# A change to a kernel

A Trainium2 kernel in raw Bass. Each change is traced through the code before it is run; then its result is given, and at the end why.

## The inputs

From the reference program:

~~~python
D_MODEL = 2048
BATCH = 1
SEQ = 256
DEPTH = 1
N_BRANCH = 4
MIX_W = D_MODEL // 4
POOL_GROUPS = 4
POOL_WINDOWS = (2, 4, 8, 16)
POOL_GC = MIX_W // POOL_GROUPS
POOL_OUT = D_MODEL // POOL_GROUPS
CONF_W = MIX_W
CONF_KERNEL = 31
SC_W = MIX_W
SC_KERNEL = 3
FN_GROUPS = 4
FN_GC = MIX_W // FN_GROUPS
OFF_A = 0
OFF_B = OFF_A + MIX_W
OFF_C = OFF_B + 2 * CONF_W
OFF_D = OFF_C + 3 * SC_W
OFF_G = OFF_D + MIX_W
N_IN = OFF_G + N_BRANCH * D_MODEL
N_GROUPS = 4
EXPERTS_PER_GROUP = 8
N_EXPERTS = N_GROUPS * EXPERTS_PER_GROUP
TOP_K = 2
D_EXPERT = D_MODEL // 4
EXPERT_BLOCK = 128
EPS = 1e-6
kernel_name = "hybrid_pool_conformer_shortconv_fnet_hmoe_adaln"
_drawn_inputs = setup_inputs
def setup_inputs(seed: int = 0) -> dict:
    key = jax.random.key(seed)
    ks = iter(jax.random.split(key, 32))
    L, D = DEPTH, D_MODEL
    def nrm(shape, scale):
        return jax.random.normal(next(ks), shape, jnp.float32) * scale
    return {
        "x": nrm((BATCH, SEQ, D), 1.0),
        "c": nrm((BATCH, D), 1.0),
        "ada_w": nrm((L, D, 6 * D), 0.5 * D ** -0.5),
        "ada_b": nrm((L, 6 * D), 0.01),
        "norm1_g": 1.0 + nrm((L, D), 0.02),
        "w_in": nrm((L, D, N_IN), D ** -0.5),
        "pool_w": nrm((L, POOL_GROUPS, POOL_GC, POOL_OUT), POOL_GC ** -0.5),
        "pool_scale": 1.0 + nrm((L, D), 0.02),
        "conf_dw_w": nrm((L, CONF_KERNEL, CONF_W), CONF_KERNEL ** -0.5),
        "conf_dw_b": nrm((L, CONF_W), 0.01),
        "conf_ln_g": 1.0 + nrm((L, CONF_W), 0.02),
        "conf_ln_b": nrm((L, CONF_W), 0.01),
        "conf_w_out": nrm((L, CONF_W, D), CONF_W ** -0.5),
        "sc_conv_w": nrm((L, SC_KERNEL, SC_W), SC_KERNEL ** -0.5),
        "sc_w_out": nrm((L, SC_W, D), SC_W ** -0.5),
        "fnet_w_out": nrm((L, MIX_W, D), MIX_W ** -0.5),
        "w_o": nrm((L, D, D), D ** -0.5),
        "norm2_g": 1.0 + nrm((L, D), 0.02),
        "rg_w": nrm((L, D, N_GROUPS), D ** -0.5),
        "rg_b": nrm((L, N_GROUPS), 0.01),
        "re_w": nrm((L, D, N_EXPERTS), D ** -0.5),
        "re_b": nrm((L, N_EXPERTS), 0.01),
        "exp_w1": nrm((L, N_EXPERTS, D, D_EXPERT), D ** -0.5),
        "exp_w3": nrm((L, N_EXPERTS, D, D_EXPERT), D ** -0.5),
        "exp_w2": nrm((L, N_EXPERTS, D_EXPERT, D), D_EXPERT ** -0.5),
        "final_g": 1.0 + nrm((D,), 0.02),
    }
def setup_inputs(seed=0):
    import zlib
    import numpy as np
    out = dict(_drawn_inputs(seed))
    spreads = {}
    factors = {'pool_scale': 16.62,
     'conf_dw_b': 8.0,
     'conf_ln_g': 21.099,
     'conf_ln_b': 34.809,
     'rg_b': 22.033,
     're_b': 30.777,
     'final_g': 7.459,
     'norm2_g': 4.314}
    for name, (base, spread) in spreads.items():
        noise = np.random.default_rng([zlib.crc32(name.encode()), seed]).standard_normal(out[name].shape)
        drawn = base * np.exp(spread * noise) if base else spread * noise
        out[name] = __import__('jax').numpy.asarray(drawn.astype(out[name].dtype))
    for name, factor in factors.items():
        out[name] = (out[name] * factor).astype(out[name].dtype)
    return out
~~~

## The kernel

This version passes the check below. Parts that the changes do not touch are left out, as marked.

~~~python
from contextlib import ExitStack
import concourse.bass as bass
from concourse import mybir
F32 = mybir.dt.float32
F32R = mybir.dt.float32r
BF16 = mybir.dt.bfloat16
I32 = mybir.dt.int32
ALU = mybir.AluOpType
ACT = mybir.ActivationFunctionType
AX_X = mybir.AxisListType.X
P = 128
D = 2048
S = 256
KT = D // P
TT = S // P
MIX = D // 4
MT = MIX // P
N_BRANCH = 4
GROUPS, PER_GROUP = 4, 8
NE = GROUPS * PER_GROUP
F = D // 4
FT = F // P
CONF_K, SC_K = 31, 3
EPS = 1e-6
POOL_WINDOWS = (2, 4, 8, 16)
OFF_A, OFF_B, OFF_C, OFF_D, OFF_G = 0, MIX, 3 * MIX, 6 * MIX, 7 * MIX
SLOT = 4096
N_SLOT = 7
W_SLOTS = 4
BW = 4
ADA = 5
H_HI = 6
AHEAD = 3
GATE_PIECES = KT // 2
ADA_FIRST = 3
HEAD = 5
ORDER = [[3, 0, 4, 1, 2]] * 3 + [[3, 0, 1, 4, 2]]
PART = MIX
NWIN = 64
MAXWIN = S // NWIN
HALF = KT // 2
CHUNKS = 8
PAIRS = S * 2
PADDED = PAIRS + NWIN
MAXPASS = NE + (PAIRS - 1) // (NWIN + 1)
NPT = MAXPASS + 1
C_N1, C_ADA, C_N2 = 0, 16, 112
C_PS, C_DWB, C_LNG, C_LNB, C_SCW = 128, 144, 148, 152, 156
C_DW = 168
C_C = C_DW + CONF_K * MT
N_COL = C_C + KT
SH1, SC1, GT1, SH2, SC2, GT2 = range(6)
K_ID, K_ONE, K_TRI, K_IO8 = 0, 128, 256, 384
K_II, K_IDX, K_PASS = 400, 464, 465
K_IO = K_PASS + MAXPASS
K_W = K_IO + NWIN
K_EPS = K_W + 3 * MAXWIN
# ... lines 58 to 63 stand in the diff
    with ExitStack() as ctx:
        def sb(name, shape, dt=F32):
            return ctx.enter_context(nc.sbuf_tensor(name, shape, dt))
        def sem(name):
            return ctx.enter_context(nc.semaphore(name))
        base = (nc.sbuf_base + 31) // 32 * 32
        ring = sb("ring", [P, N_SLOT, SLOT])
        r_h = sb("r_h", [P, KT * S])
        r_b = sb("r_b", [P, KT * S])
        r_m = sb("r_m", [P, 4096 + 2048 + 2176 + 2048])
        r_c = sb("r_c", [P, N_MIXC])
        keep = sb("keep", [P, N_KEEP])
        col = sb("col", [P, N_COL])
        mod = sb("mod", [P, 6, KT])
        scale1 = sb("scale1", [P, KT])
        scale2 = sb("scale2", [P, KT])
        ccol = col[:, C_C:C_C + KT]
        stat = sb("stat", [P, 32])
        def slot(s):
            return ring[:, s, :]
        hT = r_h[:, :].rearrange("p (c t) -> p c t", c=KT)
        x1 = r_h[:, :].rearrange("p (t d) -> p t d", t=TT)
        brT = r_b[:, :].rearrange("p (b c t) -> p b c t", b=N_BRANCH, c=MT)
        merged = r_m[:, 0:4096].rearrange("p (j t d) -> p j t d", j=4, t=TT)
        x_in = r_m[:, 0:4096].rearrange("p (t d) -> p t d", t=TT)
        x1T = r_m[:, 0:4096].rearrange("p (c t) -> p c t", c=KT)
        x1_k = x1.rearrange("p t (c q j) -> p t c j q", c=4, j=4)
        tmp = [r_m[:, 4096:5120], r_m[:, 5120:6144]]
        gt1row = ring[:, 5, 2048:4096]
        vpad = r_m[:, 6144:6144 + MT * (S + CONF_K - 1)].rearrange("p (c t) -> p c t", c=MT)
        o = 6144 + MT * (S + CONF_K - 1)
        cxpad = r_m[:, o:o + MT * (S + SC_K - 1)].rearrange("p (c t) -> p c t", c=MT)
        pq = r_m[:, 6144:6144 + 2048].rearrange("p (q n) -> p q n", q=4)
        acc = r_m[:, 8320:8320 + 2048]
        iota = r_m[:, 8320:8320 + 512]
        e0 = 9216
        pair_win = r_m[:, 10048:10304].rearrange("p (t m j) -> p t m j", t=TT, m=2)
        tok_win = r_m[:, 8880:9008].rearrange("p (t j) -> p t j", t=TT)
        tok_w = stat[:, 28:30]
        tok_last = stat[:, 30:32]
        pass_n = r_m[:, 8832:8832 + MAXPASS]
        fgrow = r_m[:, 1024:3072]
        gt2row = r_m[:, 6144:7168].rearrange("p (b n) -> p b n", b=2)
        diag2 = r_m[:, 4096:6144].rearrange("p (c k) -> p c k", c=KT)
        selw = r_m[:, 7168:7168 + TT * PADDED].rearrange("p (t j) -> p t j", t=TT)
        selw2 = r_m[:, 4096:4096 + TT * PAIRS].rearrange("p (t j) -> p t j", t=TT)
        rw = r_m[:, 7168:7168 + KT * 36].rearrange("p (c n) -> p c n", c=KT)
        silu_sb = r_m[:, e0 + 576:e0 + 832]
        rws = r_m[:, e0:e0 + KT * NWIN].rearrange("p (c n) -> p c n", c=KT)
        pool_c = r_c[:, 0:2048].rearrange("p (s q t) -> p s q t", s=TT, q=4)
        dftp = r_c[:, 2048:3072].rearrange("p (s n) -> p s n", s=TT)
        dftc = r_c[:, 3072:3328]
# ... lines 116 to 123 stand in the diff
            return r_b[:, (i - 10) * 2048:(i - 9) * 2048]
        h_hi = at("h_hi", [P, KT, S], F32R, H_HI * SLOT * 4)
        h_lo = at("h_lo", [P, KT, S], F32R, N_SLOT * SLOT * 4)
        g_lo = at("g_lo", [P, W_SLOTS, SLOT], F32R, 0)
        mix_hi = at("mix_hi", [P, 3, 1024], F32R, 188928)
        pad_hi = at("pad_hi", [P, 1024], F32R, 172032)
        m_hi_a, m_hi_b = (at(f"m_hi_{i}", [P, KT // 2, S], F32R, i * SLOT * 4) for i in (5, 6))
        m_lo = at("m_lo", [P, KT, S], F32R, 147456)
        g_hi = [mix_hi[:, 0, :], mix_hi[:, 1, :], mix_hi[:, 2, :], pad_hi[:, :]]
        xe = ring[:, 5, 0:KT * NWIN].rearrange("p (c n) -> p c n", c=KT)
# ... lines 134 to 140 stand in the diff
        sel_e = r_c[:, 576:640].bitcast(BF16).rearrange("p (t n) -> p t n", t=TT)
        hid = r_c[:, 1664:1920].rearrange("p (f n) -> p f n", f=FT)
        xs = r_c[:, 2176:2688].rearrange("p (c n) -> p c n", c=HALF)
        junk = r_m[:, 7168:8192]
        lgT = r_c[:, 1920:2176].rearrange("p (t q) -> p t q", t=TT)
        minus = r_c[:, 3072:3136].bitcast(BF16)
        root_diag = [r_c[:, 3136:3264], r_c[:, 2816:2944]]
        h_sb = r_m[:, e0:e0 + 512]
        squares = r_b[:, 0:2048]
        ident, ones, tri = keep[:, 0:128], keep[:, 128:256], keep[:, 256:384]
        io8 = keep[:, 384:400].rearrange("p (t e) -> p t e", t=TT)
        late = r_m[:, 0:2 * MIX * TT].rearrange("p (u n) -> p u n", u=2)
        mean = r_m[:, 2048:2304]
        z = r_m[:, 3072:4096].rearrange("p (c t) -> p c t", c=MT)
        def head_ada(i):
            return (slot(5), slot(6), r_b[:, :])[i % ADA_FIRST].rearrange("p (k v n) -> p k v n", k=4, v=2)
        def used(part, n):
            return HEAD * part + ORDER[part].index(n) + 1
        def ada_count(i):
            return 32 * sum(j % ADA_FIRST == i % ADA_FIRST and j % 4 != 3 and j > 0 for j in range(i + 1))
        def head_w(i):
            return ring[:, i // 2, (i % 2) * 2048:(i % 2 + 1) * 2048].rearrange("p (k n) -> p k n", k=4)
        def head_acc(part):
            return acc[:, part % 2 * 2 * PART:(part % 2 + 1) * 2 * PART].rearrange("p (v n) -> p v n", v=2)
        lg = sb("lg", [P, TT, 36])
        lrow = sb("lrow", [1, 36])
        ra = sb("ra", [P, TT, 4, PER_GROUP])
        m12 = sb("m12", [P, 2, TT, 4, PER_GROUP])
        cst = sb("cst", [P, 36])
        cst_k = sb("cst_k", [P, 36])
        r8 = sb("r8", [P, TT, 7, PER_GROUP])
        rs = sb("rs", [P, 16, TT])
        ct = sb("ct", [32, 2, P])
        stp = sb("stp", [P, NE])
        etab = sb("etab", [1, NPT], I32)
        otab = sb("otab", [1, NPT + 1], I32)
        ntab = sb("ntab", [1, 4], I32)
        ec = sb("ec", [32, 16])
        eh = sb("eh", [32, 4, MAXPASS])
        ps = ctx.enter_context(nc.psum_tensor("ps", [P, 8, 512], F32))
        def tiles(b, n=2):
            return ps[:, b:b + n, :].rearrange("p b (h t) -> p (b h) t", t=S)
# ... lines 183 to 220 left out
        ln_sum = sem("ln_sum")
        ln_step = sem("ln_step")
        sc_done = sem("sc_done")
        conf_ready = sem("conf_ready")
        pool_done = sem("pool_done")
        pool_ready = sem("pool_ready")
        dft_done = sem("dft_done")
        dft_saved = sem("dft_saved")
        chain_v = sem("chain_v")
        chain_a = sem("chain_a")
        inv_ready = sem("inv_ready")
        root_done = sem("root_done")
        row_done = sem("row_done")
        row_saved = sem("row_saved")
        x_again = sem("x_again")
        iota_in = sem("iota_in")
        wo_done = sem("wo_done")
        x1_ready = sem("x1_ready")
        rw_scaled = sem("rw_scaled")
        x1_turned = sem("x1_turned")
        x1T_ready = sem("x1T_ready")
        x1T_copied = sem("x1T_copied")
        diag_ready = sem("diag_ready")
        cst_done = sem("cst_done")
        logitT_done = sem("logitT_done")
        logitT_saved = sem("logitT_saved")
        logit_done = sem("logit_done")
        root_square = sem("root_square")
        warm_up = sem("warm_up")
        r_exp = sem("r_exp")
        r_ask = sem("r_ask")
        mask_ready = sem("mask_ready")
        pos_done = sem("pos_done")
        cnt_ready = sem("cnt_ready")
        all_sel = sem("all_sel")
        start_done = sem("start_done")
        table_ready = sem("table_ready")
        selw_ready = sem("selw_ready")
        diag2_ready = sem("diag2_ready")
        gt2_row = sem("gt2_row")
        gt2_saved = sem("gt2_saved")
        pass_n_ready = sem("pass_n_ready")
# ... lines 263 to 269 stand in the diff
        sel_ready = sem("sel_ready")
        gathered = sem("gathered")
        xe_step = sem("xe_step")
        xe_ready = sem("xe_ready")
        h_saved = sem("h_saved")
        turned = sem("turned")
# ... lines 276 to 282 stand in the diff
        added = sem("added")
        hi_ready = sem("hi_ready")
        rest_one = sem("rest_one")
        mid_ready = sem("mid_ready")
        rest_two = sem("rest_two")
        lo_ready = sem("lo_ready")
        sel_full = sem("sel_full")
        col_done = sem("col_done")
        pass_hot = sem("pass_hot")
        pass_done = sem("pass_done")
        comb_done = sem("comb_done")
        sq_done = sem("sq_done")
        fin_ready = sem("fin_ready")
        fg_in = sem("fg_in")
        half_done = sem("half_done")
        tail_comb = sem("tail_comb")
        tail_added = sem("tail_added")
        out_done = sem("out_done")
        acc_step = sem("acc_step")
        merge_step = sem("merge_step")
        reduced = sem("reduced")
        ada_v = ada_w.rearrange("(k p) n -> p k n", p=P)
        ada_kp = ada_w.rearrange("(k p) n -> k p n", p=P)
        win_v = w_in.rearrange("(k p) n -> p k n", p=P)
        wo_v = w_o.rearrange("(k p) n -> p k n", p=P)
        br_v = branch_w.rearrange("b (k p) n -> b p k n", p=P)
        x_v = x.rearrange("(t p) d -> p t d", p=P)
        out_v = out.rearrange("(t p) d -> p t d", p=P)
        e2_v = exp_w2.rearrange("e (p f) n -> e p f n", p=P)
        UNIT_COLS = [OFF_B + MIX, OFF_B, OFF_C + MIX, OFF_C + 2 * MIX, OFF_C, OFF_D, OFF_A]
        N_UNIT = len(UNIT_COLS)
        Q_UNIT = 4
        G0 = Q_UNIT + 2 * (N_UNIT - HEAD)
        ADA0 = 64
        ADA1 = ADA0
        ADA2 = ADA1 + 48
        WO0 = G0 + N_BRANCH * 8
        UNITS = N_UNIT + 16
        END = 8
        TILE_AT = [[(0, 2, 4, END)] * 4, [(4, END), (0, 2, 3, 4, END), (0, 2, 3, 4, END), (0, 2, 4, END)],
                   [(4, END), (0, 2, 3, 4, END), (0, 2, 3, 4, END), (0, 2, 4, END)],
                   [(END,), (0, 2, 3, 4, END), (0, 2, 3, 4, END), (0, 2, 3, 4, END)]]
        TILE_ISSUE = [(0, 2, 4, 6, 8, 10, 12, 14, 16), (0, 2, 3, 5, 8, 10, 13, 15, 16),
                      (0, 2, 3, 5, 8, 10, 13, 15, 16), (0, 2, 2, 4, 7, 9, 12, 14, 16)]
        def tile_buffer(g, k):
            if g < N_BRANCH - 1:
                return slot(ADA)[:, k % 2 * D:(k % 2 + 1) * D]
            return r_b[:, 1024:3072] if k % 2 else slot(ADA)[:, 2048:4096]
# ... lines 331 to 338 left out
        def _(sp):
            def load_head(part, piece):
# ... lines 341 to 343 left out
                elif i == 2:
# ... lines 345 to 362 left out
            def load_w(q, half, first):
                sp.dma_start(slot(q % W_SLOTS).rearrange("p (k n) -> p k n", k=8),
                             win_v[:, 8 * half:8 * half + 8, bass.ds(first, MIX)]
# ... lines 366 to 379 left out
            sp.dma_start(slot(BW)[:, 0:2048].rearrange("p (q n) -> p q n", q=4),
                         pool_w.rearrange("q c n -> c q n")).then_inc(bw_in, 16)
            sp.dma_start(slot(BW)[:, 2048:4096],
# ... lines 383 to 394 left out
            def load_wo(n):
                if n < W_SLOTS:
                    sp.wait_ge(g_used, 4 * (32 + n - W_SLOTS + 1))
                else:
                    sp.wait_ge(g_used, 128 + 4 * (n - W_SLOTS + 1))
                sp.dma_start(slot((WO0 + n) % W_SLOTS).rearrange("p (k n) -> p k n", k=2),
                             wo_v[:, 2 * n:2 * n + 2, :]).then_inc(w_in_sem[(WO0 + n) % W_SLOTS], 16)
            gate_w(0, 0)
            gate_w(0, 1)
            for g in range(N_BRANCH):
                for j in range(4):
                    for i in range(2):
                        x = 2 * j + 2 + i
                        if x < 8 or g < N_BRANCH - 1:
                            gate_w(g, x)
                        if g > 0 and j % 2 == 0 and i == 0:
                            sp.wait_ge(y_done, 4 * g + j)
                            sp.dma_start(slot(BW).rearrange("p (k n) -> p k n", k=4),
                                         br_v[g - 1, :, :, j * MIX:(j + 2) * MIX]).then_inc(bw_in, 16)
                        if g == N_BRANCH - 1 and j == 3:
                            load_wo(i)
                        for k in range(TILE_ISSUE[g][2 * j + i], TILE_ISSUE[g][2 * j + i + 1]):
                            ada_tile_in(g, k)
                        if g == N_BRANCH - 1 and j == 0 and i == 0:
                            sp.wait_ge(acc_zero, 1)
                            sp.dma_start(acc[0:1, :], gt1_bias).then_inc(bias_in, 16)
            def load_w2(e, h):
                sp.dma_start((slot(4), r_b[:, :])[h].rearrange("p (f n) -> p f n", f=2),
                             e2_v[bass.ds(e, 1), :, 2 * h:2 * h + 2, :].rearrange("e p f n -> (e p) f n")
                             ).then_inc(w2_in[h], 16)
            for n in range(2, 8):
                if n == 2:
                    sp.wait_ge(g_used, 8 * 16)
                    sp.dma_start(x1, x_v).then_inc(x_again, 16)
                if n == 3:
                    sp.wait_ge(row_done, 2)
                    sp.dma_start(iota, iota_const).then_inc(iota_in, 16)
                    sp.dma_start(rw.rearrange("p c n -> p (c n)"), router_w).then_inc(iota_in, 16)
                load_wo(n)
                if n == 4:
                    sp.wait_ge(y_done, 16)
                    sp.wait_ge(acc_step, ADA2 + 16)
                if n in (4, 6):
                    load_w2(0, n // 2 - 2)
# ... lines 439 to 467 stand in the diff
            more_end = sp.value_load(ntab[0:1, 3:4], min_val=EARLY, max_val=EARLY + MAXPASS - NE)
            with sp.Fori(EARLY, EARLY + MAXPASS - NE) as p:
                with sp.If(p < more_end):
                    prior = sp.value_load(etab[0:1, bass.ds(p - 1, 1)], min_val=0, max_val=NE - 1)
                    e = sp.value_load(etab[0:1, bass.ds(p, 1)], min_val=0, max_val=NE - 1)
                    load_pass(p, e, prior)
            with sp.Fori(EARLY, NE) as e:
                p = e + more
                prior = sp.value_load(etab[0:1, bass.ds(p - 1, 1)], min_val=0, max_val=NE - 1)
                load_pass(p, e, prior)
            for h in range(2):
                sp.wait_ge(w2_used, 4 * n_pass + 2 * h + 2)
                load_w2(NE - 1, h)
            sp.dma_start(fgrow, final_g.rearrange("(o d) -> o d", o=1).broadcast_to([P, D])).then_inc(fg_in, 16)
            for t in range(TT):
                for b in range(2):
                    sp.wait_ge(fin_ready, 2 * t + b + 1)
                    cols = slice(2 * b * MIX, (2 * b + 2) * MIX)
                    sp.dma_start(out_v[:, t, cols], slot(2)[:, t * D + 2 * b * MIX:t * D + (2 * b + 2) * MIX]
                                 ).then_inc(out_done, 16)
            sp.wait_ge(out_done, 64)
        @block.gpsimd
        def _(pool):
            pool.wait_ge(head_used, 3 * HEAD)
            pool.dma_start(r_c[:, :], mix_consts).then_inc(mixc_in, 16)
        @block.tensor
        def _(pe):
            mm = nc.tensor.matmul
            pe.wait_ge(const_in, 48)
            for t in range(TT):
                pe.wait_ge(xn_ready, t + 1)
            for b in range(8):
                for k in (2 * b, 2 * b + 1):
                    for t in range(TT):
                        last = nc.tensor.transpose(tiles(b, 1)[:, k % 2, t * P:(t + 1) * P],
                                                   x_in[:, t, k * P:(k + 1) * P], ident)
                last.then_inc(xT_done, 1)
            acc_k = acc.rearrange("p (c q j) -> p c j q", c=4, j=4)
            def head_sums(part):
                pe.wait_ge(acc_step, 16 * (part + 1))
                if part:
                    pe.wait_ge(part_added, 2 * part)
# ... lines 510 to 540 left out
            def unit_N(n, halves):
                for half in halves:
                    q = Q_UNIT + 2 * (n - HEAD) + half
                    pe.wait_ge(w_in_sem[q % W_SLOTS], w_count(q))
                    w = slot(q % W_SLOTS).rearrange("p (k n) -> p k n", k=8)
# ... lines 546 to 625 left out
            pw = slot(BW)[:, 0:2048].rearrange("p (q n) -> p q n", q=4)
            bw = slot(BW).rearrange("p (k n) -> p k n", k=4)
            for j in range(4):
# ... lines 629 to 631 left out
                elif j >= 2:
# ... lines 633 to 796 left out
                last.then_inc(turned, 1)
            def second(p, start, end):
                if start == 0:
                    pe.wait_ge(hid_ready, p)
                    pe.wait_ge(added, 4 * p + 1)
                for f in range(start, end):
                    pe.wait_ge(w2_in[f // 2], 16 * p)
                    for b in range(2):
                        for side in range(2):
                            q = 2 * b + side
                            last = mm(ps[side * NWIN:(side + 1) * NWIN, 4 + b, :], hid[:, f, :],
                                      chunk(CHUNKS + f)[:, q * MIX:(q + 1) * MIX],
                                      start=(f == 0), stop=(f == FT - 1))
                    last.then_inc(w2_used, 1)
            def turn_windows(p):
                pe.wait_ge(win_ready, p)
                pe.wait_ge(wT_ready, p)
                for t in range(TT):
                    last = nc.tensor.transpose(ps[:, 3, t * P:(t + 1) * P],
                                               pair_win[:, t, :, :].rearrange("p m j -> p (m j)"), ident)
                last.then_inc(win_turned, 1)
            def combine(p, i):
                t, b = i % 2, i // 2
                pe.wait_ge(yl_saved, 2 * p + b + 1)
                if i == 1:
                    pe.wait_ge(ye_saved, 2 * p + 2)
                pe.wait_ge(yh_saved, 2 * p + b + 1)
                if i == 0:
                    pe.wait_ge(wT_ready, p + 1)
                pe.wait_ge(added, 4 * p + i)
                for part in (y_hi, y_lo):
                    for side in range(2):
                        half = slice(side * NWIN, (side + 1) * NWIN)
                        last = mm(ps[:, (6, 4)[t] + side, :], pair_selT[half, t * P:(t + 1) * P], part[half, b, :],
                                  start=part is y_hi, stop=part is y_lo)
                last.then_inc(comb_done, 1)
            def gate2_row():
                pe.wait_ge(diag2_ready, 1)
                pe.wait_ge(lo_ready, 8)
                for b in range(2):
                    for side in range(2):
                        o = 4 * (2 * b + side)
# ... lines 839 to 854 stand in the diff
                        for m in range(2):
                            o = (4 * m + kk) * F
                            last = mm(ps[m * NWIN:(m + 1) * NWIN, 2, :], xe[:, k, :], w[:, o:o + F],
                                      start=(k == 0), stop=(k == KT - 1))
                    last.then_inc(w13_used, 1)
                    if not with_second and c == 0:
                        gate2_row()
                    if with_second and c == 0:
                        second(p, 0, 2)
                    if c == 1:
                        pe.wait_ge(sel_ready, p + 2)
                        pe.wait_ge(xe_ready, 2 * p + 2)
                        gather(0, sel_e)
                    if c == 1 and with_second:
                        second(p, 2, 4)
                    if with_second and c >= 2:
                        for i in range(2):
                            combine(p, 2 * (c - 2) + i)
            def first_last(p):
# ... lines 874 to 880 stand in the diff
                            o = (4 * m + kk) * F
                            last = mm(ps[m * NWIN:(m + 1) * NWIN, 2, :], xe[:, k, :], slot(c)[:, o:o + F],
                                      start=(k == 0), stop=(k == KT - 1))
                    last.then_inc(w13_used, 1)
                    if c < 2:
                        second(p, 2 * c, 2 * c + 2)
                    if c >= 2:
# ... lines 888 to 893 stand in the diff
            def gather_parts(parts):
                for i in parts:
                    for kk in range(HALF):
                        for t in range(TT):
                            last = mm(gat[:, kk, :], xparts_k[:, i, t, kk // 4, kk % 4, :], sel[:, t, 0:NWIN],
                                      start=(i == 0 and kk == 0 and t == 0), stop=(t == TT - 1 and i == 2),
                                      skip_group_check=True)
                return last
            pe.wait_ge(mid_ready, 8)
            gather_parts((0, 1))
            pe.wait_ge(lo_ready, 8)
            gather_parts((2,)).then_inc(gathered, 1)
            pe.wait_ge(pass_hot, 1)
            for w in range(MAXWIN):
                mm(ps[0:1, 1, 256:256 + MAXPASS], keep[0:32, K_IDX:K_IDX + 1], eh[:, w, :], start=(w == 0),
                   stop=(w == MAXWIN - 1))
            for w in range(MAXWIN):
                mm(ps[0:1, 1, 320:320 + MAXPASS], ec[:, 8 + w:9 + w], eh[:, w, :], start=(w == 0),
                   stop=(w == MAXWIN - 1))
            mm(ps[0:1, 1, 384:385], ones[0:32, 0:1], ct[:, 1, 0:1], start=True, stop=True)
            for w in range(MAXWIN):
                last = mm(ps[:, 1, 416:416 + MAXPASS], ec[:, 12 + w:13 + w].broadcast_to([32, P]), eh[:, w, :],
                          start=(w == 0), stop=(w == MAXWIN - 1))
# ... lines 917 to 931 stand in the diff
            more = pe.value_load(ntab[0:1, 2:3], min_val=0, max_val=MAXPASS - NE)
# ... lines 933 to 941 stand in the diff
            turn_windows(end_p)
            first_last(end_p)
            def last_second():
                pe.wait_ge(hid_ready, n_pass)
                for f in range(FT):
                    pe.wait_ge(w2_in[f // 2], 16 * n_pass)
                    for b in range(2):
                        for side in range(2):
                            q = 2 * b + side
                            last = mm(ps[side * NWIN:(side + 1) * NWIN, 2 * b, :], hid[:, f, :],
                                      chunk(CHUNKS + f)[:, q * MIX:(q + 1) * MIX], start=(f == 0), stop=(f == FT - 1))
                        if f == FT - 1:
                            last.then_inc(half_done, 1)
            def last_combine(t, b, bank):
                pe.wait_ge(ye_saved, 2 * n_pass + b + 1)
                for side in range(2):
                    half = slice(side * NWIN, (side + 1) * NWIN)
                    last = mm(ps[:, bank + side, :], pair_selT[half, t * P:(t + 1) * P].bitcast(F32), y_sb[half, b, :],
                              start=True, stop=True)
                last.then_inc(tail_comb, 1)
            turn(n_pass)
            turn_windows(n_pass)
            last_second()
            pe.wait_ge(wT_ready, n_pass + 1)
            pe.wait_ge(added, 4 * n_pass)
            last_combine(0, 0, 6)
            pe.wait_ge(added, 4 * n_pass + 1)
            last_combine(0, 1, 4)
            last_combine(1, 0, 0)
            last_combine(1, 1, 2)
        @block.scalar
        def _(act):
            A = nc.scalar.activation
            for dst, src in ((keep[:, :], keep_consts), (col[:, :], columns), (lrow[:, :], router_b)):
                act.dma_start(dst, src).then_inc(const_in, 16)
            act.wait_ge(x_loaded, 16)
            for t in range(TT):
                last = A(r_b[:, t * D:(t + 1) * D], x_in[:, t, :], ACT.Square, accum_out=stat[:, t:t + 1])
                last.then_inc(sq_done, 1)
            act.wait_ge(inv_ready, 1)
            A(stat[:, 2:4], stat[:, 2:4], ACT.Sqrt).then_inc(root_done, 1)
            act.wait_ge(root_done, 1)
# ... lines 984 to 1001 left out
            act.sem_inc(unit_saved, 5)
# ... lines 1003 to 1035 left out
            def gate_high(g, x):
# ... lines 1037 to 1041 left out
                A(g_hi[x % 4], slot(q % W_SLOTS)[:, (x % 4) * 1024:(x % 4 + 1) * 1024], ACT.Copy
                  ).then_inc(g_hi_done, 1)
            def wo_high(y):
# ... lines 1045 to 1048 left out
                A(g_hi[y % 4], slot(q % W_SLOTS)[:, (y % 4) * 1024:(y % 4 + 1) * 1024], ACT.Copy
# ... lines 1050 to 1066 left out
            with act.Fori(1, N_BRANCH - 1) as g:
# ... lines 1068 to 1139 left out
            act.sem_inc(wT_ready, 1)
            act.sem_inc(sel_ready, 1)
            act.sem_inc(yh_saved, 2)
# ... lines 1143 to 1151 left out
            def copy_hidden(p):
                act.wait_ge(w13_used, 4 * p + 8)
                A(h_sb, ps[:, 2, :], ACT.Copy).then_inc(h_saved, 1)
            def copy_windows(p):
                act.wait_ge(win_turned, p + 1)
                act.wait_ge(comb_done, 4 * p)
                A(pair_selT[:, :], ps[:, 3, 0:S], ACT.Copy).then_inc(wT_ready, 1)
# ... lines 1159 to 1163 left out
            more = act.value_load(ntab[0:1, 2:3], min_val=0, max_val=MAXPASS - NE)
            more_end = act.value_load(ntab[0:1, 3:4], min_val=EARLY, max_val=EARLY + MAXPASS - NE)
            def whole_pass(p):
                select(p)
                silu(p)
                copy_windows(p)
                for b in range(2):
                    round_output(p, b)
                copy_hidden(p)
# ... lines 1173 to 1176 left out
            with act.Fori(1, EARLY) as p:
                whole_pass(p)
            with act.Fori(EARLY, EARLY + MAXPASS - NE) as p:
                with act.If(p < more_end):
                    whole_pass(p)
            with act.Fori(EARLY, NE - 1) as e:
                whole_pass(e + more)
# ... lines 1184 to 1207 left out
        def _(v):
# ... lines 1209 to 1226 left out
            for part in range(4):
                total = head_acc(part)
                for k in range(KT):
# ... lines 1230 to 1234 left out
                    elif i == 0:
                        v.wait_ge(ada_first[k], 16)
                    elif k % 4 == 0:
# ... lines 1238 to 1269 left out
            v.sem_inc(v_ready, 1)
# ... lines 1271 to 1284 left out
            v.sem_inc(conv_done, 1)
# ... lines 1286 to 1288 left out
            v.sem_inc(cx_ready, 1)
# ... lines 1290 to 1302 left out
            v.sem_inc(sc_done, 1)
# ... lines 1304 to 1314 left out
            v.sem_inc(ln_step, 1)
# ... lines 1316 to 1331 left out
            def gate_low(g, x):
                q = (G0 + x // 4) % W_SLOTS
                v.wait_ge(g_hi_done, x + 1 + 32 * g)
                V.tensor_tensor(g_lo[:, q, (x % 4) * 1024:(x % 4 + 1) * 1024],
                                slot(q)[:, (x % 4) * 1024:(x % 4 + 1) * 1024], g_hi[x % 4].bitcast(F32),
# ... lines 1337 to 1339 left out
            V.tensor_tensor(slot(BW)[:, 0:2048], slot(BW)[:, 0:2048], slot(BW)[:, 2048:4096], ALU.mult
# ... lines 1341 to 1389 left out
            def wo_low(y):
                q = (WO0 + y // 4) % W_SLOTS
                v.wait_ge(g_hi_done, 128 + {29: 30, 30: 29}.get(y, y) + 1)
                V.tensor_tensor(g_lo[:, q, (y % 4) * 1024:(y % 4 + 1) * 1024],
                                slot(q)[:, (y % 4) * 1024:(y % 4 + 1) * 1024], g_hi[y % 4].bitcast(F32),
# ... lines 1395 to 1425 left out
            def save_x1(n, t):
                v.wait_ge(wo_done, 2 * n + t + 1)
                prod = slot(5)[:, t * MIX:(t + 1) * MIX]
# ... lines 1429 to 1501 left out
            def one_hot(first, last):
                for t in range(TT):
                    s4 = sel[:, t, first:last]
                    step(V.scalar_tensor_tensor(out=s4, in0=iota[:, first:last], scalar=rs[:, 13, t:t + 1],
                                                in1=ones[:, 0:1].broadcast_to([P, last - first]),
                                                op0=ALU.is_equal, op1=ALU.mult))
                    step(V.scalar_tensor_tensor(out=s4, in0=iota[:, first:last], scalar=rs[:, 14, t:t + 1], in1=s4,
                                                op0=ALU.is_equal, op1=ALU.add))
            one_hot(0, NWIN)
            v.sem_inc(all_sel, 1)
# ... lines 1512 to 1524 left out
            v.sem_inc(pass_hot, 1)
# ... lines 1526 to 1532 left out
            def modulated(p, half):
# ... lines 1534 to 1537 left out
                v.wait_ge(w13_used, 4 * p + 2 * half + 2)
# ... lines 1539 to 1555 left out
            def save_output(p, b):
                v.wait_ge(w2_used, 4 * p + 8)
# ... lines 1558 to 1574 left out
            v.sem_inc(added, 5)
            v.sem_inc(ye_saved, 2)
            v.sem_inc(yl_saved, 2)
            v.sem_inc(win_turned, 1)
            v.sem_inc(tok_step, 1)
# ... lines 1580 to 1584 left out
            for i, less in ((1, 1), (2, NE), (3, NE - EARLY)):
                step(V.tensor_scalar(ntab[:, i:i + 1], ps[0:1, 1, 384:385], -float(less), None, ALU.add))
            step(V.tensor_copy(pass_n, ps[:, 1, 416:416 + MAXPASS]))
            v.sem_inc(table_ready, 1)
            modulated(0, 1)
            one_hot(NWIN, PAIRS)
            v.sem_inc(sel_full, 1)
# ... lines 1592 to 1606 left out
            more = v.value_load(ntab[0:1, 2:3], min_val=0, max_val=MAXPASS - NE)
            more_end = v.value_load(ntab[0:1, 3:4], min_val=EARLY, max_val=EARLY + MAXPASS - NE)
            def whole_pass(p):
                off = v.value_load(otab[0:1, bass.ds(p, 1)], min_val=0, max_val=PAIRS)
                window(p, off, tok_w)
                modulated(p, 1)
                hidden(p)
                modulated(p + 1, 0)
                for b in range(2):
                    save_output(p, b)
                for b in range(2):
                    output_low(p, b)
                for i in range(4):
                    add_moe(p, i)
            modulated(1, 0)
            with v.Fori(1, EARLY) as p:
                whole_pass(p)
            with v.Fori(EARLY, EARLY + MAXPASS - NE) as p:
                with v.If(p < more_end):
                    whole_pass(p)
            with v.Fori(EARLY, NE - 1) as e:
                whole_pass(e + more)
# ... lines 1629 to 1662 left out
            def scaled(t, b):
                v.wait_ge(root_done, 5 + t)
                cols = slice(2 * b * MIX, (2 * b + 2) * MIX)
                V.scalar_tensor_tensor(out=slot(2)[:, t * D + 2 * b * MIX:t * D + (2 * b + 2) * MIX],
# ... lines 1667 to 1676 left out
def constants():
# ... lines 1678 to 1690 left out
    keep[:, K_W:K_W + MAXWIN] = EARLY - 1 - i[:, None] + w
    keep[:, K_LATE] = i >= EARLY
# ... lines 1693 to 1757 left out
~~~

## The check

Each version is built for the chip and then run in the instruction-level simulator with its race detector on. The run must end, and the outputs must be finite and agree with the reference within bounds. A version can fail by a data race, a semaphore race, a deadlock, NaN or inf, wrong values, a read of memory that it has not written, or a refusal by the build. The simulator fills memory that was never written with NaN and refuses most reads of bytes that still belong to an earlier tile.

## Change 1, to the kernel above

~~~diff
--- before.py
+++ after.py
@@ -58,6 +58,7 @@
 K_LATE = K_EPS + 1
 N_KEEP = K_LATE + 1
 EARLY = NE // 2
+RING = 5
 N_MIXC = 1024 * 3 + 256
 def build(nc, x, ada_w, w_in, pool_w, pool_scale, branch_w, w_o, router_w, exp_w13, exp_w2, final_g,
           columns, router_b, gt1_bias, keep_consts, mix_consts, iota_const, out):
@@ -116,8 +117,15 @@
         spare = r_m[:, 0:4096]
         def at(name, shape, dt, offset):
             return nc.alloc_sbuf_tensor_at(name, shape, dt, offset=base + offset)
-        early_buffers = [spare, slot(1), slot(2), slot(3)]
+        def quarter_buffer(q):
+            return (spare, slot(1), slot(2), slot(3), slot(0))[q % RING]
+        def early_buffers(p):
+            return [quarter_buffer(4 * p + c) for c in range(4)]
         late_buffers = [slot(c) for c in range(4)]
+        late_in = (4, 1, 2, 3)
+        in_offset = [0, 32, 32, 32, 48]
+        def early_landed(p):
+            return [16 * ((4 * p + c) // RING + 1) + in_offset[(4 * p + c) % RING] for c in range(4)]
         def chunk(i):
             if i < 10:
                 return ring[:, i // 2, (i % 2) * 2048:(i % 2 + 1) * 2048]
@@ -134,7 +142,7 @@
         y_sb = ring[:, 5, 1024:2048].rearrange("p (b n) -> p b n", b=2)
         y_lo = at("y_lo", [P, 2, MIX], F32R, 5 * SLOT * 4 + 4096)
         y_hi = at("y_hi", [P, 2, MIX], F32R, 188928 + 640 * 4)
-        pair_selT = at("pair_selT", [P, S], F32R, 147456 + 256 * 4)
+        pair_selT = at("pair_selT", [P, S], F32R, 147456 + 5120 * 4)
         xparts = at("xparts", [P, 3, TT, D], BF16, 90112)
         xparts_k = xparts[:, :, :, :].rearrange("p i t (c q j) -> p i t c j q", c=4, j=4)
         sel = r_c[:, 0:576].bitcast(BF16).rearrange("p (t j) -> p t j", t=TT)
@@ -263,7 +271,7 @@
         win_ready = sem("win_ready")
         win_turned = sem("win_turned")
         wT_ready = sem("wT_ready")
-        w13_in = [sem(f"w13_in{c}") for c in range(4)]
+        w13_in = [sem(f"w13_in{i}") for i in range(RING)]
         w2_in = [sem(f"w2_in{i}") for i in range(2)]
         w13_used = sem("w13_used")
         w2_used = sem("w2_used")
@@ -276,7 +284,6 @@
         silu_done = sem("silu_done")
         hid_ready = sem("hid_ready")
         ye_saved = sem("ye_saved")
-        first_in = sem("first_in")
         yh_saved = sem("yh_saved")
         yl_saved = sem("yl_saved")
         tok_step = sem("tok_step")
@@ -439,29 +446,34 @@
             def load_w13(e, c, buffer, landed):
                 sp.dma_start(buffer, exp_w13[bass.ds(e, 1), c, :, :].rearrange("e p n -> (e p) n")
                              ).then_inc(landed, 16)
+            def load_early(q):
+                load_w13(q // 4, q % 4, quarter_buffer(q), w13_in[q % RING])
             for c in (1, 2):
                 sp.wait_ge(g_used, 128 + 4 * (5 + c))
-                load_w13(0, c, slot(c), w13_in[c])
+                load_early(c)
             sp.wait_ge(wo_done, 8)
-            load_w13(0, 3, slot(3), w13_in[3])
-            load_w13(1, 0, slot(0), w13_in[0])
+            load_early(3)
+            load_early(4)
             sp.wait_ge(logitT_done, 2)
-            load_w13(0, 0, spare, first_in)
+            load_early(0)
             def load_pass(p, e, prior):
                 sp.wait_ge(w13_used, 4 * p + 1)
-                load_w13(e, 0, slot(0), w13_in[0])
+                load_w13(e, 0, slot(0), w13_in[late_in[0]])
                 for c in (1, 2):
                     sp.wait_ge(w2_used, 4 * p + 2 * c)
                     load_w2(prior, c - 1)
                     sp.wait_ge(w13_used, 4 * p + c + 1)
-                    load_w13(e, c, slot(c), w13_in[c])
+                    load_w13(e, c, slot(c), w13_in[late_in[c]])
                 sp.wait_ge(w13_used, 4 * p + 4)
-                load_w13(e, 3, slot(3), w13_in[3])
-            for c in (1, 2, 3):
-                sp.wait_ge(w13_used, 4 + c + 1)
-                load_w13(1, c, slot(c), w13_in[c])
-            with sp.Fori(2, EARLY) as p:
-                load_pass(p, p, p - 1)
+                load_w13(e, 3, slot(3), w13_in[late_in[3]])
+            for p in range(1, EARLY):
+                for c in range(4):
+                    if p > 1 and c in (1, 2):
+                        sp.wait_ge(w2_used, 4 * p + 2 * c)
+                        load_w2(p - 1, c - 1)
+                    if p > 1 or c > 0:
+                        sp.wait_ge(w13_used, 4 * p + c)
+                        load_early(4 * p + c)
             sp.wait_ge(table_ready, 1)
             n_pass = sp.value_load(ntab[0:1, 0:1], min_val=NE, max_val=MAXPASS)
             more = sp.value_load(ntab[0:1, 2:3], min_val=0, max_val=MAXPASS - NE)
@@ -839,16 +851,13 @@
                         last = mm(ps[side * NWIN:(side + 1) * NWIN, 6 + b, :], ones[:, 0:NWIN], diag2[:, o:o + 4, :],
                                   start=True, stop=True)
                 last.then_inc(gt2_row, 1)
-            def first(p, with_second, buffers):
+            def early_sems(p):
+                return [(4 * p + c) % RING for c in range(4)]
+            def first(p, with_second, buffers, in_sems, landed):
                 for c in range(4):
                     if c % 2 == 0:
                         pe.wait_ge(xe_ready, 2 * p + c // 2 + 1)
-                    if not with_second and c == 0:
-                        pe.wait_ge(first_in, 16)
-                    elif c == 0:
-                        pe.wait_ge(w13_in[c], 16 * p)
-                    else:
-                        pe.wait_ge(w13_in[c], 16 * p + 16)
+                    pe.wait_ge(w13_in[in_sems[c]], landed[c])
                     w = buffers[c]
                     for kk in range(4):
                         k = 4 * c + kk
@@ -874,7 +883,7 @@
                 for c in range(4):
                     if c % 2 == 0:
                         pe.wait_ge(xe_ready, 2 * p + c // 2 + 1)
-                    pe.wait_ge(w13_in[c], 16 * p + (16 if c else 0))
+                    pe.wait_ge(w13_in[late_in[c]], 16 * p)
                     for kk in range(4):
                         k = 4 * c + kk
                         for m in range(2):
@@ -888,6 +897,9 @@
                         for i in range(2):
                             combine(p, 2 * (c - 2) + i)
             pe.sem_inc(w13_used, 4)
+            for i in range(RING):
+                if in_offset[i]:
+                    pe.sem_inc(w13_in[i], in_offset[i])
             pe.sem_inc(w2_used, 8)
             pe.sem_inc(comb_done, 4)
             pe.wait_ge(all_sel, 1)
@@ -917,15 +929,17 @@
             last.then_inc(pass_done, 1)
             pe.wait_ge(xe_ready, 1)
             gather(1, sel)
-            first(0, False, early_buffers)
-            def whole_pass(p, buffers):
+            first(0, False, early_buffers(0), early_sems(0), early_landed(0))
+            def whole_pass(p, buffers, in_sems, landed):
                 pe.wait_ge(xe_ready, 2 * p + 1)
                 gather(1, sel_e)
                 turn(p)
                 turn_windows(p)
-                first(p, True, buffers)
-            with pe.Fori(1, EARLY) as p:
-                whole_pass(p, late_buffers)
+                first(p, True, buffers, in_sems, landed)
+            with pe.Fori(0, (EARLY - 1) // RING) as lap:
+                for r in range(1, RING + 1):
+                    whole_pass(RING * lap + r, early_buffers(r), early_sems(r),
+                               [n + 64 * lap for n in early_landed(r)])
             pe.wait_ge(table_ready, 1)
             n_pass = pe.value_load(ntab[0:1, 0:1], min_val=NE, max_val=MAXPASS)
             end_p = pe.value_load(ntab[0:1, 1:2], min_val=NE - 1, max_val=MAXPASS - 1)
@@ -933,9 +947,10 @@
             more_end = pe.value_load(ntab[0:1, 3:4], min_val=EARLY, max_val=EARLY + MAXPASS - NE)
             with pe.Fori(EARLY, EARLY + MAXPASS - NE) as p:
                 with pe.If(p < more_end):
-                    whole_pass(p, late_buffers)
+                    whole_pass(p, late_buffers, late_in, [16 * p] * 4)
             with pe.Fori(EARLY, NE - 1) as e:
-                whole_pass(e + more, late_buffers)
+                p = e + more
+                whole_pass(p, late_buffers, late_in, [16 * p] * 4)
             pe.wait_ge(xe_ready, 2 * end_p + 1)
             gather(1, sel_e)
             turn(end_p)
~~~

### Trace

1. Hunks in order.
- `RING = 5` is added.
- `quarter_buffer`, `early_buffers(p)`, `late_in`, `in_offset` and `early_landed` are added. Early weight quarters now rotate over spare and slots 1, 2, 3, 0.
- `pair_selT` moves from byte 147456 + 1024 to 147456 + 20480.
- `w13_in` grows to five semaphores, and `first_in` goes.
- SP gets `load_early`. The early passes are unrolled in Python and `load_pass` uses `late_in`.
- PE: `first` and `whole_pass` take semaphores and counts, and `first_last` waits 16*p.
- PE adds `in_offset` to `w13_in` with `sem_inc`.
- PE's early loop becomes three laps of five passes, and the late loops pass `late_in`.

2. Where does `pair_selT` now lie? The ring holds 7*4096*4 = 114688 bytes, r_h ends at 131072 and r_b at 147456, so r_m starts at 147456. The old place was r_m[256:512], inside `spare = r_m[:, 0:4096]`. The new place is r_m[5120:5376]. Its names are `tmp[1]` (5120:6144), `diag2` (4096:6144) and the end of `selw2` (4096 + 2*512 = 5120, exclusive). So `selw2` ends exactly where it begins, with no overlap.

3. Can the first write to `pair_selT` overtake the read of `diag2`? `copy_windows(1)` has `act.wait_ge(win_turned, p + 1)`, which is 2. One unit is `v.sem_inc(win_turned, 1)`. The second is the last transpose of `turn_windows(1)` on PE, issued after `first(0)`, where `gate2_row()` reads `diag2`. The Trainium skill's TensorE page says matmuls start and complete in program order, so that increment comes after the read. `diag2` itself is written before `diag2_ready`, which PE waited for. Closed by the win_turned wait.

4. Is `tmp[1]` used during the passes? Its uses stand in omitted lines. The printed definitions of the pair windows, `selw2` and `gt2row` do not reach 5120:5376; `tmp` cannot be followed further.

5. What else lives in `spare` while it is in the rotation? The printed aliases of r_m[0:4096] are `merged`, `x_in`, `x1T`, `m_lo`, `late`, `mean`, `z` and `fgrow`. `x1T` is covered for load 0 by `sp.wait_ge(logitT_done, 2)`, as before. `fgrow` (1024:3072) is loaded at the end after `w2_used >= 4*n_pass + 4`. Spare's last early quarter is q = 60, read in pass 15. PE must run on through all later passes before that count, so the order holds. The old `pair_selT` was the conflicting tenant, and it has left.

6. Does each early load wait for its buffer's old reader? The load is `sp.wait_ge(w13_used, 4 * p + c)`, that is q. PE first adds 4, so count q means quarters 0..q-5 are done.
- q = 5 (p=1, c=1) waits 5: quarter 0 is done and spare is free.
- q = 6 waits 6: quarter 1 is done and slot 1 is free.
- q = 34 waits 34: quarter 29 is done, and 34%5 = 29%5 = 4, slot 0.
- q = 63 waits 63: quarter 58 is done, slot 3.

The preloads 1, 2, 3, 4 and 0 keep their old waits; q = 4 still goes to slot 0 after `wo_done` 8.

7. Do the landed counts match? The formula gives 16*(q//5 + 1) + offset.
- Pass 0: index 0 at 16; indices 1, 2, 3 at 16 + 32 = 48.
- Pass 1: q=4, index 4, 16+48 = 64; q=5, index 0, 32; q=6, index 1, 64; q=7, index 2, 64.
- Pass 8 is lap 1, r=3: q=32 has 32%5=2, and base q=12 gives 16*3+32=80, plus 64 = 144. Directly: 16*7+32 = 144.
- Pass 15 is lap 2, r=5: q=60, base q=20 gives 80, plus 128 = 208, and 16*13 = 208.

A lap advances q by 20, a multiple of 5, so buffers and indices from r alone are right. `pe.Fori(0, 15//5)` gives laps 0, 1, 2 and passes 1..15.

8. Can a later DMA's increments complete an earlier wait? The skill's DMA page warns about two in-flight DMAs on one semaphore. On index 1, q=6 is issued only after quarter 1 has been multiplied, hence after its wait passed. By step 6 the same holds for every q and q+5. One DMA per index is in flight, and a full 16 means all data landed.

9. Is the extra source, `pe.sem_inc(w13_in[i], in_offset[i])`, harmful? It may be unordered against the DMAs of q = 1, 2, 3, 4. Only PE waits on these semaphores, and it adds before its first wait in its own stream. At wait 48 the only increments possible are 32 from PE, already issued, and 16 from q=1; both are needed, so no other set meets it. The DMA page also says to dedicate one semaphore, zero at first DMA use, and to wait for multiples of 16. All sums are multiples of 16, but PE's addition can land before q=4's first increment. The printed waits only compare totals, so the count stays exact; a builder check on this is a remaining risk.

10. Hand-over to the late passes. Early totals: indices 1, 2, 3 get 13 loads, 208 + 32 = 240; index 4 gets 12 (q=4..59), 192 + 48 = 240. Pass 16 adds 16, giving 256 = 16*16, the value PE waits for. Buffers: c=0 into slot 0 waits w13_used 65, quarter 60 done, while slot 0's last reader is 59. c=1 waits 66, quarter 61; c=2 waits 67, quarter 62; c=3 waits 68, quarter 63. All match. `first_last(end_p)` waits 16*end_p on (4,1,2,3), whose last load is expert NE-1 in that pass. It reads `slot(c)`, the late buffers. Index 0 is not waited for any more.

11. Deadlock over w2? For p=2, c=1 SP waits w2_used 6. PE added 8, so the count is already past it; is the WAR then lost? The addition is `pe.sem_inc(w2_used, 8)`, and `second(p)` adds 4 per pass starting at p=1. Needed before loading w2(1), half 0 at p=2: 8 + 2 = 10 = 4*2 + 2. The line waits `4 * p + 2 * c` = 8 + 2 = 10, so the figure 6 was a slip. It means `second(1, 0, 2)` is done. c=2 waits 12, `second(1, 2, 4)` done. These sit in pass 1 after c=0 and c=1, needing q=4 and q=5, issued earlier. For p=15, w2 waits 62 and 64 need `second(14)`, whose quarters 56 and 57 were issued an iteration before. No cycle.

12. Does w2 stay in step? Early p=2..15 loads experts 1..14, and `load_pass(16, 16, 15)` loads 15. `second(p)` waits 16*p: one load from the preload plus one each pass. Agrees.

13. Operands and names. `spare` was already PE's moving operand in pass 0. `n + 64 * lap` and `RING * lap + r` are expressions like the existing `e + more` and `16 * p + 16`, with the integer at left in the first. Expert indices as plain integers were already used in `load_w13(0, ...)`. Printed uses of `first_in` and of the list `early_buffers` have all been replaced. Semaphore number is unchanged: five plus none against four plus one.

14. Weighing. No printed line gives a fault. The riskiest new access is the DMA of q=5 into spare, formerly holding `pair_selT`; the move to r_m[5120:5376] and the wait `w13_used >= 5` close it. Residual doubts are the omitted users of `tmp` and the mixed-source semaphores. The forecast is a pass.

Verdict before the run: it passes the check (chance of passing: 80 in 100).

### Result

The version passed the check. It also gave the right result on a Trainium2 chip.

## Why change 1 passed

A near version failed with a semaphore race:

~~~text
SemaphoreRace: SP (I-412) increments semaphore 205:w13_in1 from 32 to 48 and is not ordered after PE (I-4128)'s wait for it >= 32, which can be met by SP (I-402) (incremented it to 32) and also by this update: on hardware the wait may pass after either.
~~~

From that version to this one (the hunks that bear on the fault; 3 others are left out):

~~~diff
--- before.py
+++ after.py
@@ -123,4 +123,8 @@
             return [quarter_buffer(4 * p + c) for c in range(4)]
         late_buffers = [slot(c) for c in range(4)]
+        late_in = (4, 1, 2, 3)
+        in_offset = [0, 32, 32, 32, 48]
+        def early_landed(p):
+            return [16 * ((4 * p + c) // RING + 1) + in_offset[(4 * p + c) % RING] for c in range(4)]
         def chunk(i):
             if i < 10:
@@ -268,5 +272,5 @@
         win_turned = sem("win_turned")
         wT_ready = sem("wT_ready")
-        w13_in = [sem(f"w13_in{c}") for c in range(4)]
+        w13_in = [sem(f"w13_in{i}") for i in range(RING)]
         w2_in = [sem(f"w2_in{i}") for i in range(2)]
         w13_used = sem("w13_used")
@@ -444,22 +447,24 @@
                 sp.dma_start(buffer, exp_w13[bass.ds(e, 1), c, :, :].rearrange("e p n -> (e p) n")
                              ).then_inc(landed, 16)
+            def load_early(q):
+                load_w13(q // 4, q % 4, quarter_buffer(q), w13_in[q % RING])
             for c in (1, 2):
                 sp.wait_ge(g_used, 128 + 4 * (5 + c))
-                load_w13(0, c, slot(c), w13_in[c])
+                load_early(c)
             sp.wait_ge(wo_done, 8)
-            load_w13(0, 3, slot(3), w13_in[3])
-            load_w13(1, 0, slot(0), w13_in[0])
+            load_early(3)
+            load_early(4)
             sp.wait_ge(logitT_done, 2)
-            load_w13(0, 0, spare, first_in)
+            load_early(0)
             def load_pass(p, e, prior):
                 sp.wait_ge(w13_used, 4 * p + 1)
-                load_w13(e, 0, slot(0), w13_in[0])
+                load_w13(e, 0, slot(0), w13_in[late_in[0]])
                 for c in (1, 2):
                     sp.wait_ge(w2_used, 4 * p + 2 * c)
                     load_w2(prior, c - 1)
                     sp.wait_ge(w13_used, 4 * p + c + 1)
-                    load_w13(e, c, slot(c), w13_in[c])
+                    load_w13(e, c, slot(c), w13_in[late_in[c]])
                 sp.wait_ge(w13_used, 4 * p + 4)
-                load_w13(e, 3, slot(3), w13_in[3])
+                load_w13(e, 3, slot(3), w13_in[late_in[3]])
             for p in range(1, EARLY):
                 for c in range(4):
@@ -469,5 +474,5 @@
                     if p > 1 or c > 0:
                         sp.wait_ge(w13_used, 4 * p + c)
-                        load_w13(p, c, quarter_buffer(4 * p + c), w13_in[c])
+                        load_early(4 * p + c)
             sp.wait_ge(table_ready, 1)
             n_pass = sp.value_load(ntab[0:1, 0:1], min_val=NE, max_val=MAXPASS)
@@ -847,14 +852,11 @@
                                   start=True, stop=True)
                 last.then_inc(gt2_row, 1)
-            def first(p, with_second, buffers):
+            def early_sems(p):
+                return [(4 * p + c) % RING for c in range(4)]
+            def first(p, with_second, buffers, in_sems, landed):
                 for c in range(4):
                     if c % 2 == 0:
                         pe.wait_ge(xe_ready, 2 * p + c // 2 + 1)
-                    if not with_second and c == 0:
-                        pe.wait_ge(first_in, 16)
-                    elif c == 0:
-                        pe.wait_ge(w13_in[c], 16 * p)
-                    else:
-                        pe.wait_ge(w13_in[c], 16 * p + 16)
+                    pe.wait_ge(w13_in[in_sems[c]], landed[c])
                     w = buffers[c]
                     for kk in range(4):
@@ -896,4 +898,7 @@
                             combine(p, 2 * (c - 2) + i)
             pe.sem_inc(w13_used, 4)
+            for i in range(RING):
+                if in_offset[i]:
+                    pe.sem_inc(w13_in[i], in_offset[i])
             pe.sem_inc(w2_used, 8)
             pe.sem_inc(comb_done, 4)
@@ -925,14 +930,15 @@
             pe.wait_ge(xe_ready, 1)
             gather(1, sel)
-            first(0, False, early_buffers(0))
-            def whole_pass(p, buffers):
+            first(0, False, early_buffers(0), early_sems(0), early_landed(0))
+            def whole_pass(p, buffers, in_sems, landed):
                 pe.wait_ge(xe_ready, 2 * p + 1)
                 gather(1, sel_e)
                 turn(p)
                 turn_windows(p)
-                first(p, True, buffers)
+                first(p, True, buffers, in_sems, landed)
             with pe.Fori(0, (EARLY - 1) // RING) as lap:
                 for r in range(1, RING + 1):
-                    whole_pass(RING * lap + r, early_buffers(r))
+                    whole_pass(RING * lap + r, early_buffers(r), early_sems(r),
+                               [n + 64 * lap for n in early_landed(r)])
             pe.wait_ge(table_ready, 1)
             n_pass = pe.value_load(ntab[0:1, 0:1], min_val=NE, max_val=MAXPASS)
~~~

The easiest place to break is one semaphore serving two loads in flight. A DMA raises its semaphore by 16 in all. The Trainium skill's DMA page says that with two DMAs on one semaphore a wait can pass before the awaited one has landed.

The near version already had five buffers but counted on `w13_in[c]`. There quarter q = 9 (p = 2, c = 1) shares `w13_in1` with q = 5 (p = 1, c = 1), yet `sp.wait_ge(w13_used, 4 * p + c)` asks only for 9. After PE's initial 4, that means quarters 0 to 4 are finished. Nothing there orders q = 9 after PE's wait for q = 5, which is `16 * p + 16` = 32, or after q = 5's own increments. The message reports this case: a raise from 32 to 48 not ordered after a wait for 32. Matching its ids to q = 5 and q = 9 follows from these counts.

Here `load_early` uses `w13_in[q % RING]`, so the next load on that semaphore is q + 5. Its `w13_used` count of q + 5 means PE has finished quarter q, hence passed its wait. `in_offset` brings indices 1 to 4 to 240 after the early passes, so the late waits at 16*p continue without a gap.

The trace in hindsight. The forecast was right. Step 8 decided it: one load in flight per index, because q + 5 is issued only after quarter q is multiplied. Steps 6, 7 and 10 supply the numbers, and they recount correctly: 144, 208, 240 and 256.

Step 11 first says "SP waits w2_used 6"; the value is 4*2 + 2*1 = 10, as the same step then corrects.

Step 4 rested on left-out lines for `tmp`. The simulator pass settles that doubt for the simulated run, and also step 9's doubt whether the checker would refuse PE's additions to DMA semaphores. The chip result was right as well.

To carry over. When a buffer ring gets longer than the period of its landing semaphores, check that each load's wait proves the reader has passed its wait for the previous load on that same semaphore, or that this previous load has landed, not only that the buffer is free.
